# A change to a kernel

A Trainium2 kernel in raw Bass. Each change is traced through the code before it is run; then its result is given, and at the end why.

## The inputs

From the reference program:

~~~python
D_MODEL = 1024
BATCH = 1
SEQ = 512
DEPTH = 2
N_A_LAYERS = DEPTH // 2
N_B_LAYERS = DEPTH - N_A_LAYERS
CONV_WIDTH = 3
D_FF = 2816
N_HEADS = 8
QK_NOPE_DIM = 128
QK_ROPE_DIM = 64
V_HEAD_DIM = 128
Q_LORA_RANK = 512
KV_LORA_RANK = 256
ROPE_THETA = 10000.0
RMS_EPS = 1e-6
Q_BLOCK = 128
DEPTH_2 = 1
HEAD_DIM = 64
A_GROUPS = 4
A_WIDTH = A_GROUPS * HEAD_DIM
CHUNK = 128
B_HEADS = 6
B_WIDTH = B_HEADS * HEAD_DIM
DIL_PAIRS = ((128, 1), (512, 4), (2048, 16))
C_HEADS_PER_GROUP = 2
C_GROUPS = len(DIL_PAIRS)
C_HEADS = C_GROUPS * C_HEADS_PER_GROUP
C_WIDTH = C_HEADS * HEAD_DIM
C_DILATIONS = tuple(d for (w, d) in DIL_PAIRS for _ in range(C_HEADS_PER_GROUP))
N_OFFSETS = DIL_PAIRS[0][0] // DIL_PAIRS[0][1] + 1
MIX_WIDTH = A_WIDTH + B_WIDTH + C_WIDTH
IN_WIDTH = 2 * A_WIDTH + 3 * B_WIDTH + 3 * C_WIDTH
EPS = 1e-6
N_MOD = 6
_drawn_inputs = setup_inputs
def setup_inputs(seed=0):
    out = dict(first_inputs(seed))
    for name, value in second_inputs(seed + 1).items():
        if name != "x":
            out[name + "_2"] = value
    return out
def setup_inputs(seed=0):
    import zlib
    import numpy as np
    out = dict(_drawn_inputs(seed))
    spreads = {}
    factors = {'b_mix_norm': 8.0,
     'b_q_norm': 8.0,
     'kv_in_norm': 8.0,
     'kv_norm': 8.0,
     'ffn_norm': 2.939,
     'g_sgu_2': 5.374,
     'conv_b_2': 4.281,
     'b_sp_2': 2.811}
    for name, (base, spread) in spreads.items():
        noise = np.random.default_rng([zlib.crc32(name.encode()), seed]).standard_normal(out[name].shape)
        drawn = base * np.exp(spread * noise) if base else spread * noise
        out[name] = __import__('jax').numpy.asarray(drawn.astype(out[name].dtype))
    for name, factor in factors.items():
        out[name] = (out[name] * factor).astype(out[name].dtype)
    return out
~~~

## The kernel

This version passes the check below. Parts that the changes do not touch are left out, as marked.

~~~python
from contextlib import ExitStack
import numpy as np
import concourse.bass as bass
from concourse import mybir
F32 = mybir.dt.float32
F32R = mybir.dt.float32r
I32 = mybir.dt.int32
BF16 = mybir.dt.bfloat16
ACT = mybir.ActivationFunctionType
ALU = mybir.AluOpType
AX_X = mybir.AxisListType.X
P = 128
D = 1024
KD = D // P
S = 512
# ... lines 16 to 23 left out
MLA_SCALE = float((NOPE + ROPE) ** -0.5)
HD = 64
A_W, B_W, C_W = 256, 384, 384
GROUPS = A_W // HD
B_HEADS = B_W // HD
# ... lines 29 to 37 left out
LINE = 4 * S
# ... lines 39 to 49 left out
def const_layout():
    at, out = 0, {}
    for name, n in (("ident", P), ("ones", P), ("tri", P), ("causal_neg", P), ("strict", P),
# ... lines 53 to 82 left out
def build(nc, w_tiles, ada_tiles, c_in, x_in, vec_in, const_in, rope_in, mask_in, gsgu_in, wsp_in, pos_in, out):
# ... lines 84 to 86 left out
    V = vec_layout()
    C = const_layout()
    ctx = ExitStack()
    with ctx:
        def sb(name, shape, dt=F32, stack=ctx, align=32):
            return stack.enter_context(nc.sbuf_tensor(name, shape, dt, align_bytes=align))
        def sem(name):
            return ctx.enter_context(nc.semaphore(name))
        vec = sb("vec", [P, -(-V["width"] // 16) * 16])
        cst = sb("cst", [P, C["width"]])
        mask16 = sb("mask16", [P, 3, P], BF16)
# ... lines 98 to 102 left out
        X = sb("X", [P, KD, S], align=LINE)
        XH = sb("XH", [P, KD, S], F32R, align=LINE)
        XL = sb("XL", [P, KD, S], F32R, align=LINE)
# ... lines 106 to 117 left out
        st = ExitStack()
        CV = sb("CV", [P, KD, S], F32, st)
        MH = sb("MH", [P, KD, S], F32R, st, align=LINE)
        ML = sb("ML", [P, KD, S], F32R, st, align=LINE)
        st.close()
        st = ExitStack()
        HH = sb("HH", [P, FF, S], F32R, st, align=LINE)
        HL = sb("HL", [P, FF, S], F32R, st, align=LINE)
        st2 = ExitStack()
        TG = sb("TG", [P, S + 16], F32, st2)
        TU = sb("TU", [P, S + 16], F32, st2)
        CG = sb("CG", [P, S], F32, st2)
        CU = sb("CU", [P, S], F32, st2)
        st2.close()
        ada01 = sb("ada01", [P, 2, D], F32, st)
        st.close()
        ADA_SLOT = (ada01[:, 0, :], ada01[:, 1, :], trig[:, :, :].rearrange("p a b -> p (a b)"))
        crow = RAB[:, :, :].rearrange("p a b -> p (a b)")
        st = ExitStack()
        QXH = sb("QXH", [P, KD, S], F32R, st, align=LINE)
        QXL = sb("QXL", [P, KD, S], F32R, st, align=LINE)
        st.close()
        st = ExitStack()
        KN = sb("KN", [P, HEADS, S], F32, st)
        VT = sb("VT", [P, HEADS, S], F32, st)
        KR = sb("KR", [P, S], F32, st)
        QN = sb("QN", [P, HEADS, S], F32, st)
        QR = sb("QR", [P, HEADS // 2, S], F32, st)
        stat = sb("stat", [P, 4, 4 * HEADS], F32, st)
        st2 = ExitStack()
        CL = sb("CL", [P, KKV, S], F32, st2)
        CLH = sb("CLH", [P, KKV, S], F32R, st2, align=LINE)
        CLL = sb("CLL", [P, KKV, S], F32R, st2, align=LINE)
        QL = sb("QL", [P, KQ, S], F32, st2)
        st2.close()
        OH = sb("OH", [P, HEADS, S], F32R, st, align=LINE)
        OL = sb("OL", [P, HEADS, S], F32R, st, align=LINE)
        st.close()
        st = ExitStack()
        FT = sb("FT", [P, 12, S], F32, st)
        CB = sb("CB", [P, 4, S], F32, st)
# ... lines 159 to 165 stand in the diff
        PC = [sb(f"PC{i}", [P, S + 2 * P], F32, st) for i in range(2)]
        cstat = sb("cstat", [P, 4, 8], F32, st)
        st2 = ExitStack()
        VU = sb("VU", [P, 4, S], F32, st2)
        U = VU[:, :, A_W:S]
        VV = sb("VV", [P, 4, A_W], F32, st2)
        VN = sb("VN", [P, 4, A_W], F32, st2)
        vst = sb("vst", [P, 3, 4 * GROUPS], F32, st2)
        posi = sb("posi", [P, S], I32, st2)
        st2.close()
        st2 = ExitStack()
        ZB = [sb(f"ZB{i}", [P, 2, S], F32, st2) for i in range(6)]
        EB = [sb(f"EB{i}", [P, 2, S], F32, st2) for i in range(5)]
# ... lines 179 to 185 stand in the diff
        PB = [SQ[:, 0, :], SQ[:, 1, :], RA[:, :], RB[:, :]]
        SB = (4, 5, 2, 3)
        PS = ctx.enter_context(nc.psum_tensor("ps", [P, 8 * S], F32))
        ps = [PS[:, i * S:(i + 1) * S] for i in range(8)]
        MIXED = (ps[7], ps[4])
        s_in = {n: sem(f"s_in_{n}") for n in ("x0", "x1", "x2", "x3", "c", "vec", "const", "rope", "gsgu", "wsp", "mask", "pos")}
        s_raw = [sem(f"s_raw{i}") for i in range(RAW)]
# ... lines 193 to 216 left out
        s_dve = sem("s_dve")
# ... lines 218 to 253 left out
        s_y2l = sem("s_y2l")
        s_z = sem("s_z")
        s_zb = sem("s_zb")
        s_ln = sem("s_ln")
        s_sp = sem("s_sp")
        s_r = sem("s_r")
        s_wa = sem("s_wa")
# ... lines 261 to 266 stand in the diff
        s_cn = sem("s_cn")
        s_ct = sem("s_ct")
        s_cc = sem("s_cc")
        s_co = sem("s_co")
        s_fin = sem("s_fin")
        s_out = sem("s_out")
        block = ctx.enter_context(nc.Block())
        def vcol(name, i):
            first = V[name][0]
            return vec[:, first + i:first + i + 1] if isinstance(i, int) else vec[:, bass.ds(i + first, 1)]
        def cc(name):
            return cst[:, C[name][0]:C[name][0] + C[name][1]]
# ... lines 279 to 292 left out
        RB_AT = {n: i for i, n in enumerate((N_A, N_F0, N_KV, N_LK, N_F1))}
# ... lines 294 to 299 left out
        def pair_half(t, p, half):
            return t[:, 2 * p:2 * p + 2, half * 2 * P:(half + 1) * 2 * P]
        def by_head(bank):
            return bank[:, :].rearrange("p (g q) -> p g q", g=2)
        def block_a(a):
            return a // 8 * 2 + a % 2, a % 8 // 2
        STEPS_B = [(c, kb) for c in range(B_HEADS // 2) for kb in (3, 2, 1, 0)]
        BLOCKS_B = len(STEPS_B)
        KEYS_AT = N_TOK + 2 * (B_W // P)
        BESIDE = {KEYS_AT + 2 * i: i for i in range(3)}
# ... lines 310 to 318 stand in the diff
                self.eng, self.s, self.n, self.i, self.per = eng, s, 0, None, 0
            def enter(self, i, per):
                self.i, self.per, self.base = i, per, self.n
            def leave(self):
                assert self.n - self.base == self.per, (self.n - self.base, self.per)
                self.n, self.i = self.base, None
            def step(self, ins):
# ... lines 326 to 329 left out
            def link(self, ins):
                self.step(ins)
                self.wait()
# ... lines 333 to 347 left out
        def _(sp):
# ... lines 349 to 366 left out
            for t in range(RAW, NT):
# ... lines 368 to 379 left out
                if t == T0["DN0"] + 3 * KD + 2:
                    sp.wait_ge(s_ada, ADA * KD)
                    for half in range(2):
                        sp.dma_start(trig[:, half, :], rope_in[half]).then_inc(s_in["rope"], 16)
# ... lines 384 to 388 left out
        def _(pool):
# ... lines 390 to 395 left out
            def modulated(e):
                for k in range(1, KD, 2):
                    pool.wait_ge(s_xh, KD * e + k + 1)
                    nc.gpsimd.tensor_tensor(XL[:, k, :], MB[k % 4], f32(XH[:, k, :]), ALU.subtract)\
                        .then_inc(s_xlp, 1)
            def lo_tiles(first, end):
                start = -(-first // RAW) * RAW
                for t in range(first, min(start, end)):
# ... lines 404 to 420 left out
        def _(act):
# ... lines 422 to 437 left out
            def square(n, m, k, src):
                act.wait_ge(s_acc, m + (ACC0[n] - 1))
                nc.scalar.activation(SQ[:, k % 2, :], src, ACT.Square).then_inc(s_sq, 1)
# ... lines 441 to 575 left out
            for a in range(BLOCKS_A):
                L = (block_a(a)[1] + 1) * P
# ... lines 578 to 580 left out
                nc.scalar.activation(PB[a % 4][:, 0:L], ps[SB[a % 4]][:, 0:L], ACT.Exp,
                                     bias=stat[:, 1, a:a + 1], scale=MLA_SCALE,
# ... lines 583 to 594 left out
            act.dma_start(MK[:, :], mask_in.bitcast(BF16)).then_inc(s_in["mask"], 16)
# ... lines 596 to 599 left out
            def modulated(nb0, shift):
                for m in range(KD):
                    act.wait_ge(s_nb, nb0 + m + 1)
                    b = mod[:, shift * KD + m:shift * KD + m + 1]
                    if m % 2 == 0:
                        nc.scalar.activation(XH[:, m, :], MB[m % 4], ACT.Identity, bias=b).then_inc(s_xh, 1)
                    else:
                        ch.link(nc.scalar.activation(MB[m % 4], MB[m % 4], ACT.Identity, bias=b))
                        nc.scalar.activation(XH[:, m, :], MB[m % 4], ACT.Copy).then_inc(s_xh, 1)
            modulated(NB_M2, 0)
            def weight(b):
                N = S - STEPS_B[b][1] * P
                act.wait_ge(s_wa, b + 1)
                nc.scalar.activation(ZB[b % 6][:, :, 0:N], ZB[b % 6][:, :, 0:N], ACT.Exp).then_inc(s_w, 1)
            def pair_hi(c):
                act.wait_ge(s_bo, PAIR_END[c] + 1)
                nc.scalar.activation(XH[:, 2 + c, :], ps[BANK_B[c]][:, :], ACT.Copy).then_inc(s_y2h, 1)
            def log_part(b):
# ... lines 618 to 622 left out
                ch.link(nc.scalar.activation(E, ZB[b % 6][:, :, 0:N], ACT.Abs))
                ch.link(nc.scalar.activation(E, E, ACT.Exp, scale=-1.0))
                nc.scalar.activation(E, E, ACT.Ln, bias=1.0).then_inc(s_ln, 1)
            def stick(i):
                if 0 <= i - 1 < BLOCKS_B:
                    log_part(i - 1)
                if 0 <= i - 3 < BLOCKS_B:
                    weight(i - 3)
                if i - 5 in PAIR_END[:-1]:
                    pair_hi(PAIR_END.index(i - 5))
            for k in range(22):
# ... lines 634 to 641 left out
                    nc.scalar.activation(VV[:, :, :], VU[:, :, 0:A_W], ACT.Gelu_apprx_tanh).then_inc(s_gelu, 1)
                    nc.scalar.activation(U, U, ACT.Gelu_apprx_tanh).then_inc(s_gelu, 1)
                if k == 9:
                    act.wait_ge(s_vs, 1)
                    nc.scalar.activation(vst[:, 1, :], vst[:, 0, :], ACT.Sqrt, bias=epsc[:, 0:1], scale=1.0 / HD)\
                        .then_inc(s_vr, 1)
                if k == KEYS_AT:
                    nc.scalar.preload_act_table_set("natural_log_exp_and_others")
# ... lines 650 to 688 stand in the diff
            modulated(NB_F2, 3)
            up(2, "UP2", True)
            residual("DN2", 3, None, N_END)
            token_root(N_END)
        @block.vector
        def _(dve):
            ch = Chain(dve, s_dve)
            v = nc.vector
            v.memset(epsc[:, 0:1], EPS).then_inc(s_set, 1)
            def zero_pads():
                ch.step(v.memset(TG[:, 0:2], 0.0))
                ch.link(v.memset(TU[:, 0:2], 0.0))
# ... lines 701 to 705 left out
            def inverse(n, dst):
                dve.wait_ge(s_root, n + 1)
                v.reciprocal(dst[:, :], dst[:, :]).then_inc(s_rb, 1)
                dve.wait_ge(s_rb, RB_AT[n] + 1)
                ch.link(v.memset(acc[:, :], 0.0))
            def lo_half(dst_h, dst_l, src, g, done_h, sem_l):
                dve.wait_ge(*done_h)
                v.scalar_tensor_tensor(dst_l, src, g, f32(dst_h), ALU.mult, ALU.subtract).then_inc(sem_l, 1)
            def product(M, i=0, per=0):
                dve.wait_ge(s_pe, i * per + DONE_M[M])
            def adaln(n, i, k):
                for q in range(ADA):
                    a = i * (4 * ADA) + (ADA * (KD * n + k) + q)
                    dve.wait_ge(s_ada_in[q], i * 64 + 16 * (KD * n + k + 1))
                    dst = mod[:, a:a + 1] if isinstance(a, int) else mod[:, bass.ds(a, 1)]
                    w = ADA_SLOT[q]
                    v.scalar_tensor_tensor(w, w, 1.0, crow, ALU.mult, ALU.mult, accum_out=dst).then_inc(s_ada, 1)
            def early_sums(n):
                at_end = APART.index(n)
                dve.wait_ge(s_early, 2 + at_end)
                if n == N_FIN:
                    ch.link(v.tensor_scalar(nt[:, 6, :], ps[5][:, 0:4], D * EPS, None, ALU.add))
                    ch.link(v.scalar_tensor_tensor(nt[:, 7, :], nt[:, 6, :], EPS, ps[5][:, 4:8], ALU.mult, ALU.add))
                else:
                    ch.link(v.tensor_copy(nt[:, 6, :], ps[5][:, 0:4]))
# ... lines 731 to 733 left out
            def residual(phase, tiles_per_m, e, gname, n, gate=None, modulation=None, second=False, then=None):
                per = 4 * tiles_per_m
                def body(i):
                    for k in range(4):
# ... lines 738 to 741 left out
                        bank = ps[M % 4][:, :]
                        if gate is None:
                            ins = v.tensor_tensor(at(X, m), bank, at(X, m), ALU.add)
                        else:
                            g = gm[:, gate, m:m + 1] if isinstance(m, int) else \
                                gm[:, gate, :][:, bass.ds(m, 1)]
                            ins = v.scalar_tensor_tensor(at(X, m), bank, g, at(X, m), ALU.mult, ALU.add)
                        ins.then_inc(s_ev, 1)
                        if gname:
                            lo_half(at(XH, m), at(XL, m), at(X, m), vcol(gname, m), (s_xh, m + (KD * e + 1)), s_xl)
                        if n in APART and m == KD - 1:
# ... lines 753 to 755 left out
                            continue
# ... lines 757 to 762 left out
            def conv(dst, src, w, j, chunks, last):
                ch.link(v.tensor_scalar(dst, src[:, 2:S + 2], vcol(w, j + 2 * chunks), None, ALU.mult))
                ch.link(v.scalar_tensor_tensor(dst, src[:, 1:S + 1], vcol(w, j + chunks), dst, ALU.mult, ALU.add))
                last(v.scalar_tensor_tensor(dst, src[:, 0:S], vcol(w, j), dst, ALU.mult, ALU.add))
# ... lines 767 to 770 left out
            def up(f, phase, deferred):
                w = f"ffn_conv{f}"
                zero_pads()
                def evict(M, i, pad):
                    product(M, i, 4)
                    if deferred:
                        ins = v.tensor_tensor(pad[:, 2:S + 2], ps[M % 4][:, :], rb[:, :], ALU.mult)
# ... lines 778 to 780 left out
                def older_taps(dst, src, j, n, last):
                    dve.wait_ge(s_tap, n)
                    ch.link(v.scalar_tensor_tensor(dst[:, :], src[:, 1:S + 1], vcol(w, j + 2 * FF), dst[:, :],
                                                   ALU.mult, ALU.add))
                    last(v.scalar_tensor_tensor(dst[:, :], src[:, 0:S], vcol(w, j), dst[:, :], ALU.mult, ALU.add))
# ... lines 786 to 788 left out
                def body(i):
                    for j in range(2):
# ... lines 791 to 799 left out
                        older_taps(CU, TU, jj + FF, taps + 2, ch.link)
                        dve.wait_ge(s_sg, jj + (FF * f + 1))
                        if deferred:
                            ins = v.tensor_tensor(CU[:, :], CU[:, :], CG[:, :], ALU.mult)
                        else:
                            ins = v.scalar_tensor_tensor(CU[:, :], CU[:, :], vcol("conv_b", jj + FF), CG[:, :],
# ... lines 806 to 809 left out
            ch.link(v.memset(acc[:, :], 0.0))
# ... lines 811 to 816 left out
            def a_ch(i):
                for k in range(2):
                    for half, dst in enumerate((CG, CU)):
                        M = M0["A_CH"] + 2 * k + half
                        product(M, i, 4)
                        v.tensor_tensor(dst[:, :], ps[M % 4][:, :], rb[:, :], ALU.mult).then_inc(s_ev, 1)
# ... lines 823 to 855 left out
            def rope(M, dst, scale=1.0):
# ... lines 857 to 865 left out
                v.tensor_tensor(dst, RA[:, :], RB[:, :], ALU.add).then_inc(s_qk, 1)
            def take(aux, dst):
                dve.wait_ge(s_aux, aux + 1)
                v.tensor_copy(dst, ps[5 + aux % 2][:, :].rearrange("p (n f) -> p n f", n=4)).then_inc(s_auxev, 1)
# ... lines 870 to 940 left out
            v.tensor_copy(mask16[:, 0, :], cc("ident")).then_inc(s_m16, 1)
            v.tensor_copy(mask16[:, 1, :], cc("causal_neg")).then_inc(s_m16, 1)
            v.tensor_copy(mask16[:, 2, :], cc("strict_neg")).then_inc(s_m16, 1)
# ... lines 944 to 947 left out
            for a in range(BLOCKS_A + 3):
                if a < BLOCKS_A:
                    L = (block_a(a)[1] + 1) * P
# ... lines 951 to 955 left out
                if 0 <= b:
                    L = (block_a(b)[1] + 1) * P
# ... lines 958 to 971 left out
            for half in range(2):
                v.memset(rbl[:, half * (S // 2):(half + 1) * (S // 2)], 0.0).then_inc(s_acc2, 1)
# ... lines 974 to 992 left out
            def modulated(e, nb0, row, shift, r):
                for m in range(KD + 1):
# ... lines 995 to 1002 left out
                    if k >= 0 and k % 2 == 0:
                        dve.wait_ge(s_xh, KD * e + k + 1)
                        v.scalar_tensor_tensor(XL[:, k, :], MB[k % 4],
# ... lines 1006 to 1012 left out
            two_pi = 2.0 * np.pi
# ... lines 1014 to 1018 left out
            def positions():
                dve.wait_ge(s_in["pos"], 16)
                ch.link(v.tensor_copy(rbl[:, :], posi[:, :]))
                ch.link(v.tensor_scalar(rbl[:, :], rbl[:, :], vcol("inv_freq", 0), None, ALU.mult))
            def angle(dst, quarter):
                ch.link(v.tensor_scalar(acc[:, :], rbl[:, :], 1.0 / two_pi, quarter, ALU.mult, ALU.add))
                ch.link(v.tensor_scalar(acc[:, :], acc[:, :], magic, None, ALU.add))
                ch.link(v.tensor_scalar(acc[:, :], acc[:, :], -magic, None, ALU.add))
                ch.link(v.scalar_tensor_tensor(dst[:, :], acc[:, :], -part1, rbl[:, :], ALU.mult, ALU.add))
                ch.link(v.scalar_tensor_tensor(dst[:, :], acc[:, :], -part2, dst[:, :], ALU.mult, ALU.add))
                ch.link(v.scalar_tensor_tensor(dst[:, :], acc[:, :], -part3, dst[:, :], ALU.mult, ALU.add))
                ch.link(v.tensor_scalar(dst[:, :], dst[:, :], quarter * two_pi, limit, ALU.add, ALU.min))
                v.tensor_scalar(dst[:, :], dst[:, :], -limit, None, ALU.max).then_inc(s_arg, 1)
            def in_tile(k):
                M = M0["IN2F"] + k - N_TOK
                if k in (3, 7):
                    first, dst = ((M0["IN2"], VU), (M0["IN2"] + 4, CB))[k // 4]
                    for n in range(4):
                        product(first + n)
                        v.tensor_copy(dst[:, n, :], ps[(first + n) % 4][:, :]).then_inc(s_ev, 1)
# ... lines 1039 to 1042 left out
                elif k < KEYS_AT:
                    product(M)
                    v.tensor_scalar(FT[:, k - N_TOK + 6, :], ps[M % 4][:, :], QK_SCALE if k < N_TOK + 3 else 1.0, None,
                                    ALU.mult).then_inc(s_ev, 1)
                else:
                    if k == KEYS_AT:
                        dve.wait_ge(s_trig, 2)
                    rope(M, FT[:, k - KEYS_AT, :], scale=QK_SCALE if k < KEYS_AT + 3 else 1.0)
            def by_group(t):
                return t.rearrange("p n (g c) -> p (n g) c", g=GROUPS)
            def v_squares():
                dve.wait_ge(s_gelu, 1)
                ch.link(v.tensor_tensor(VN[:, :, :], VV[:, :, :], VV[:, :, :], ALU.mult))
                v.reduce_sum(vst[:, 0, :], by_group(VN[:, :, :]), AX_X).then_inc(s_vs, 1)
            def v_norm():
                dve.wait_ge(s_vr, 1)
                ch.link(v.reciprocal(vst[:, 2, :], vst[:, 1, :]))
                ch.link(v.tensor_tensor(by_group(VN[:, :, :]), by_group(VV[:, :, :]),
                                        vst[:, 2, :].unsqueeze(2).to_broadcast([P, 4 * GROUPS, HD]), ALU.mult))
# ... lines 1062 to 1064 left out
            def gating():
                dve.wait_ge(s_mixed, 1)
                dve.wait_ge(s_gelu, 2)
                for g in range(GROUPS):
                    last = v.scalar_tensor_tensor(
                        YA[:, :, g * HD:(g + 1) * HD],
                        MIXED[g // 2][:, (g % 2) * 256:(g % 2) * 256 + 256].rearrange("p (n c) -> p n c", n=4),
                        vcol("b_sp", g), U[:, :, g * HD:(g + 1) * HD], ALU.add, ALU.mult)
# ... lines 1073 to 1084 left out
            def exponent(b):
                kb = STEPS_B[b][1]
                N = S - kb * P
                Z = ZB[b % 6][:, :, 0:N]
                dve.wait_ge(s_r, b + 1)
                v.tensor_tensor(Z, Z, both(BANK_R, kb * P, S), ALU.subtract).then_inc(s_wa, 1)
            def pair_lo(c):
                dve.wait_ge(s_y2h, 2 + c + 1)
                v.tensor_tensor(XL[:, 2 + c, :], ps[BANK_B[c]][:, :], f32(XH[:, 2 + c, :]), ALU.subtract)\
                    .then_inc(s_y2l, 1)
            def stick(i):
                if 0 <= i - 2 < BLOCKS_B:
                    softplus(i - 2)
                if 0 <= i - 3 < BLOCKS_B:
                    exponent(i - 3)
                if i < BLOCKS_B:
                    logits(i)
                if i - 6 in PAIR_END[:-1]:
                    pair_lo(PAIR_END.index(i - 6))
            for k in range(22):
# ... lines 1105 to 1116 left out
                if k == 5:
                    angle(RB, 0.25)
                    ch.link(v.memset(acc[:, :], 0.0))
                if k == 8:
                    v_squares()
                if k == 10:
                    v_norm()
                if k == 14:
# ... lines 1125 to 1145 stand in the diff
                    for c in range(A_W // P):
# ... lines 1147 to 1170 stand in the diff
            token_inverse(N_F2)
            ch.link(v.memset(acc[:, :], 0.0))
            dve.wait_ge(s_bc, 4)
            modulated(E_F2, NB_F2, 1, 3, ps[4])
            up(2, "UP2", False)
            residual("DN2", 3, None, None, N_END, gate=3)
            whole_sums(N_END)
# ... lines 1178 to 1183 left out
        def _(pe):
            mm = nc.tensor.matmul
# ... lines 1186 to 1193 left out
            def dot(bank, t, blk, xh, xl, first, last):
                h = WH[t % SPL][:, blk * P:(blk + 1) * P]
                lo = WL[t % SPL][:, blk * P:(blk + 1) * P]
                mm(bank, h, xh, start=first, stop=False)
                mm(bank, h, xl, start=False, stop=False)
                return mm(bank, lo, xh, start=False, stop=last)
            def wide(t, M, i=0, per=0, before=None, src=(XH, XL), ready=True, within=None):
# ... lines 1201 to 1203 left out
                for k in range(KD):
                    if before:
                        before(k)
                    last = dot(ps[M % 4][:, :], t, k, src[0][:, k, :], src[1][:, k, :], k == 0, k == KD - 1)
# ... lines 1208 to 1210 left out
            def two_tiles(t, M, before):
# ... lines 1212 to 1215 left out
                for j, k in ((0, 0), (0, 1), (1, 0), (0, 2), (1, 1), (0, 3), (0, 4), (1, 2), (0, 5), (1, 3), (0, 6),
# ... lines 1217 to 1219 left out
                    last = dot(ps[(M + j) % 4][:, :], t + j, k, XH[:, k, :], XL[:, k, :], k == 0, k == KD - 1)
# ... lines 1221 to 1227 left out
            def sum_squares(n):
                pe.wait_ge(s_acc, ACC0[n + 1])
                mm(ps[4][:, :], cc("ones"), acc[:, :], start=True, stop=True).then_inc(s_ssum, 1)
            def token_squares(src, col, bank=ps[4], signal=s_ssum):
                for n in range(4):
                    last = mm(bank[:, col + n:col + n + 1], src[:, n * P:(n + 1) * P], cc("ones")[:, 0:1],
                              start=True, stop=True)
                last.then_inc(signal, 1)
            def spread(count, bank, row):
                pe.wait_ge(s_dg, count)
                for n in range(4):
                    last = mm(bank[:, n * P:(n + 1) * P], nt[:, row, n:n + 1].to_broadcast([P, P]), cc("ident"),
# ... lines 1240 to 1253 left out
            def out_product(phase, src, ready):
                def body(i):
                    for k in range(4):
                        wide(T0[phase] + k, M0[phase] + k, i, 4, ready if k == 0 else None, src)
                repeat(pe, KD // 4, body)
            out_product("A_OUT", (MH, ML), lambda k: pe.wait_ge(s_yl, k + 1))
            def up(f, phase, e, n):
                def body(i):
                    start = isinstance(i, int)
                    for k in range(4):
# ... lines 1264 to 1267 left out
                        if start and n is None and k < 2:
                            if k == 0:
                                two_tiles(T0[phase], M0[phase], inputs(e))
                            continue
# ... lines 1272 to 1299 left out
                    last = nc.tensor.transpose(ps[5 + aux % 2][:, n * P:(n + 1) * P], AT[:, aux % 2, n::4], cc("ident"))
# ... lines 1301 to 1355 left out
            for t in range(6):
                tile_ready(T0["UQ"] + t)
                for j in range(2):
                    M = M0["UQ"] + 2 * t + j
                    bank_free(M)
                    for k in range(KQ):
                        if t == 0 and j == 0:
                            pe.wait_ge(s_ll, KKV + k + 1)
                        last = dot(ps[M % 4][:, :], T0["UQ"] + t, KQ * j + k, XH[:, k, :], XL[:, k, :],
# ... lines 1365 to 1369 left out
            for a in range(BLOCKS_A + 4):
                if a < BLOCKS_A and a % 2 == 0:
                    for c in (a, a + 1):
                        h, qb = block_a(c)
                        L, bank = (qb + 1) * P, ps[SB[c % 4]]
                        if c >= 4:
                            pe.wait_ge(s_p, c - 3)
                        mm(bank[:, 0:L], QN[:, h, qb * P:L], KN[:, h, 0:L], start=True, stop=False)
                        mm(bank[:, L - P:L], mask16[:, 0, :], mask16[:, 1, :], start=False, stop=False,
                           skip_group_check=True)
                    for c in (a, a + 1):
                        h, qb = block_a(c)
                        L, half, bank = (qb + 1) * P, h % 2 * HD, ps[SB[c % 4]]
                        mm(bank[:, 0:L], QR[half:half + HD, h // 2, qb * P:L], KR[half:half + HD, 0:L],
                           start=False, stop=True).then_inc(s_s, 1)
                b = a - 2
                if 0 <= b < BLOCKS_A:
# ... lines 1387 to 1389 left out
                    for kb in range(block_a(b)[1] + 1):
                        last = nc.tensor.transpose(ps[6 + b % 2][:, kb * P:(kb + 1) * P],
                                                   PB[b % 4][:, kb * P:(kb + 1) * P], cc("ident"))
                    last.then_inc(s_pt, 1)
                b = a - 4
                if 0 <= b:
# ... lines 1396 to 1400 left out
                    for kb in range(qb + 1):
                        last = mm(ps[qb // 2][:, at_q:at_q + P], VT[:, h, kb * P:(kb + 1) * P],
                                  AT[:, b % 2, kb * P:(kb + 1) * P], start=kb == 0, stop=kb == qb)
# ... lines 1404 to 1418 left out
            def gated():
                pe.wait_ge(s_ya, 1)
                for c in range(A_W // P):
                    for n in range(4):
                        last = nc.tensor.transpose(ps[2 + c][:, n * P:(n + 1) * P], YA[:, n, c * P:(c + 1) * P],
                                                   cc("ident"))
                    last.then_inc(s_aux, 1)
            def stick(i):
                if 0 <= i - 3 < BLOCKS_B:
                    suffix_sums(i - 3)
                if i < BLOCKS_B:
                    products(i)
                if 0 <= i - 4 < BLOCKS_B:
                    values(i - 4)
            def products(b):
                c, kb = STEPS_B[b]
                N = S - kb * P
# ... lines 1436 to 1439 left out
                for i in range(2):
                    half = i * HD
                    mm(ps[BANK_Z[i]][:, 0:N], FT[half:half + HD, 9 + c, kb * P:(kb + 1) * P],
                       FT[half:half + HD, 6 + c, kb * P:S], start=True, stop=True)
                for i in range(2):
                    last = mm(ps[BANK_Z[i]][:, 0:P], mask16[:, 0, :], mask16[:, 2, :], start=False, stop=True,
                              skip_group_check=True)
                last.then_inc(s_z, 1)
            def suffix_sums(b):
                kb = STEPS_B[b][1]
                N = S - kb * P
                pe.wait_ge(s_sp, b + 1)
                if b > 0:
                    pe.wait_ge(s_wa, b)
                for i in range(2):
                    bank = ps[BANK_R[i]]
                    if kb < 3:
                        mm(bank[:, (kb + 1) * P:S], cc("strict"), EB[(b - 1) % 5][:, i, 0:N - P], start=False, stop=True,
                           skip_group_check=True)
                    last = mm(bank[:, kb * P:S], cc("tri"), EB[b % 5][:, i, 0:N], start=kb == 3, stop=True,
                              skip_group_check=True)
                last.then_inc(s_r, 1)
            def values(b):
                c, kb = STEPS_B[b]
                N = S - kb * P
                pe.wait_ge(s_w, b + 1)
                if b == 8:
                    pe.wait_ge(s_y2l, 2)
                for i in range(2):
                    half = i * HD
                    last = mm(ps[BANK_B[c]][half:half + HD, kb * P:S],
                              BV[:, kb, (2 * c + i) * HD:(2 * c + i + 1) * HD], ZB[b % 6][:, i, 0:N],
# ... lines 1472 to 1493 stand in the diff
                if k in (0, 4):
                    token_group(T0["IN2"] + k, M0["IN2"] + k, 4, S, block_of, inputs(E_M2) if k == 0 else None)
                elif k in (8, 9):
                    wide(T0["IN2R"] + k - 8, M0["IN2R"] + k - 8)
                elif k >= N_TOK:
                    wide(T0["IN2F"] + k - N_TOK, M0["IN2F"] + k - N_TOK)
                if k in (9, 10):
                    turn(k - 9, M0["IN2R"] + k - 9)
                if k == 12:
                    pe.wait_ge(s_ws, 1)
                    pe.wait_ge(s_vn, 1)
                    for g in range(GROUPS):
                        last = mm(MIXED[g // 2][:, (g % 2) * 256:(g % 2) * 256 + 256]
                                  .rearrange("p (n c) -> p n c", n=4),
                                  WS[:, g, :], VN[:, :, g * HD:(g + 1) * HD], start=True, stop=True)
                    last.then_inc(s_mixed, 1)
                if k == KEYS_AT:
                    pe.wait_ge(s_ev, M0["IN2F"] + KEYS_AT - N_TOK)
                if k in BESIDE:
                    stick(BESIDE[k])
            stick(len(BESIDE))
# ... lines 1515 to 1560 stand in the diff
            token_squares(acc, 0, ps[5], s_early)
            pe.wait_ge(s_sq, SQ0[N_F2 + 1])
            token_squares(SQ[:, 1, :], 0)
            spread(3, ps[4], 4)
            up(2, "UP2", E_F2, None)
            down(2, "DN2")
            pe.wait_ge(s_acc, ACC0[N_END + 1])
            token_squares(acc, 0, ps[5], s_early)
# ... lines 1569 to 1571 left out
def constants():
    C = const_layout()
    i = np.arange(P)
    c = np.zeros((P, C["width"]), np.float32)
    def put(name, a):
        c[:, C[name][0]:C[name][0] + C[name][1]] = a
    put("ident", i[:, None] == i[None, :])
    put("ones", 1.0)
    put("tri", i[:, None] >= i[None, :])
    put("causal_neg", np.where(i[None, :] <= i[:, None], 0.0, NEG))
    put("strict", i[:, None] < i[None, :])
    put("strict_neg", np.where(i[:, None] < i[None, :], 0.0, NEG))
    inv = (1.0 / (np.float32(THETA) ** (np.arange(0, ROPE, 2, dtype=np.float32) / np.float32(ROPE)))).astype(np.float32)
    ang = np.arange(S, dtype=np.float32)[:, None] * inv[None, :]
    row = i % 32
    sign = np.where(i % 64 < 32, 1.0, -1.0).astype(np.float32)
    rope = np.stack([np.cos(ang).T[row], np.sin(ang).T[row] * sign[:, None]]).astype(np.float32)
    inv2 = (np.float32(THETA) ** (-np.arange(0, HD, 2, dtype=np.float32) / np.float32(HD))).astype(np.float32)
    mask1 = np.zeros((P, 4, S), np.float32)
    k = np.arange(S)
    for r in range(4):
        q = r + 4 * i
        d = q[:, None] - k[None, :]
# ... lines 1595 to 1601 stand in the diff
    from concourse.bass_utils import run_bass_kernel_spmd as _run
    a = {k: np.asarray(v) for k, v in inputs.items()}
    const, rope, mask, inv2, sign = constants()
    def chunks(v):
        v = v.reshape(-1, P)
        return v.T
    V = vec_layout()
    parts = {
# ... lines 1610 to 1618 left out
    vec = np.ascontiguousarray(np.concatenate([parts[n] for n in V if n != "width"], axis=1))
    assert vec.shape == (P, V["width"])
    def tiles(w, cols=None):
        w = w if cols is None else w[:, cols]
        kc, n = w.shape[0] // P, w.shape[1] // P
        t = w.reshape(kc, P, n, P).transpose(2, 0, 1, 3)
        if kc > BLK:
            pad = -kc % BLK
            t = np.concatenate([t, np.zeros((n, pad, P, P), t.dtype)], axis=1)
        t = t.reshape(-1, BLK, P, P).transpose(0, 2, 1, 3)
        return t.reshape(-1, P, TILE)
    def rows_first(w, cols, width):
        w = w[:, cols]
        per = BLK * P // width
        t = w.reshape(-1, per, P, w.shape[1] // width, width).transpose(3, 0, 2, 1, 4)
        return t.reshape(-1, P, TILE)
    def interleave(*starts):
        firsts, n = starts[:-1], starts[-1]
        return np.concatenate([np.arange(f + j * P, f + (j + 1) * P) for j in range(n) for f in firsts])
    hw = np.arange(NOPE + ROPE)
    uq_cols = np.concatenate([h * (NOPE + ROPE) + hw[NOPE:] for h in range(HEADS)]
                             + [h * (NOPE + ROPE) + hw[:NOPE] for h in range(HEADS)])
    dkv_cols = np.concatenate([np.arange(KV_LORA + ROPE), KV_LORA + np.arange(ROPE)])
    offs = np.cumsum([0, A_W, A_W, B_W, B_W, B_W, C_W, C_W, C_W])
    a_u, a_v, b_q, b_k, b_v, c_q, c_k, c_v = [np.arange(offs[i], offs[i + 1]) for i in range(8)]
    ukv_w = np.arange(HEADS * (NOPE + VD)).reshape(HEADS, 2, P)
    in2_rows = np.concatenate([a_v, a_u, c_v[:P], b_v])
    in2_cols = np.concatenate([b_q, b_k, c_q, c_k])
    up_cols = interleave(0, D_FF, FF)
    w_all = np.ascontiguousarray(np.concatenate([
        tiles(a["a_w_in"][0], interleave(D, 2 * D, KD)), tiles(a["a_w_in"][0], np.arange(D)),
        tiles(a["a_w_out"][0]), tiles(a["ffn_w_up"][0], up_cols), tiles(a["ffn_w_down"][0]),
        tiles(a["w_dkv"], dkv_cols), tiles(a["b_w_dq"][0]), tiles(a["w_ukv"], ukv_w[:, 0].reshape(-1)),
        rows_first(a["w_ukv"], ukv_w[:, 1].reshape(-1), S), tiles(a["b_w_uq"][0], uq_cols),
# ... lines 1653 to 1658 left out
    arrays = {
        "w_tiles": w_all, "ada_tiles": np.ascontiguousarray(a["w_ada_2"][0].T).reshape(6 * KD, P, D),
        "c_in": np.ascontiguousarray(np.broadcast_to(a["c_2"][0], (P, D))),
        "x_in": np.ascontiguousarray(a["x"][0].T.reshape(KD, P, S).transpose(1, 0, 2)),
        "vec_in": vec, "const_in": const, "rope_in": rope, "mask_in": mask,
        "gsgu_in": np.ascontiguousarray(np.broadcast_to(a["g_sgu_2"][0], (P, A_W))),
        "wsp_in": np.ascontiguousarray(a["w_sp_2"][0].transpose(2, 0, 1)),
        "pos_in": np.ascontiguousarray(np.broadcast_to(a["positions_2"][0], (P, S))),
# ... lines 1667 to 1674 left out
    return np.ascontiguousarray(got.transpose(1, 0, 2).reshape(D, S).T)[None]
~~~

## The check

Each version is built for the chip and then run in the instruction-level simulator with its race detector on. The run must end, and the outputs must be finite and agree with the reference within bounds. A version can fail by a data race, a semaphore race, a deadlock, NaN or inf, wrong values, a read of memory that it has not written, or a refusal by the build. The simulator fills memory that was never written with NaN and refuses most reads of bytes that still belong to an earlier tile.

## Change 1, to the kernel above

~~~diff
--- before.py
+++ after.py
@@ -159,7 +159,7 @@
         CV0, BV = CB[:, :, 0:P], CB[:, :, P:S]
         CV12 = sb("CV12", [P, 4, 2 * P], F32, st)
         WS = sb("WS", [P, GROUPS, P], F32, st)
-        MK = sb("MK", [P, 4 * S + 2 * P], BF16, st)
+        MK = sb("MK", [P, 5 * S], BF16, st)
         st2 = ExitStack()
         YA = sb("YA", [P, 4, A_W], F32, st2)
         st2.close()
@@ -179,7 +179,7 @@
         st2.close()
         st2 = ExitStack()
         PC += [sb(f"PC{i}", [P, S + 2 * P], F32, st2) for i in (2, 3)]
-        PCT = [sb(f"PCT{i}", [P, S + 2 * P], F32, st2) for i in range(4)]
+        PCT = sb("PCT", [P, 4, S + 2 * P], F32, st2)
         st2.close()
         st.close()
         MB = (AT[:, 0, :], SQ[:, 0, :], AT[:, 1, :], SQ[:, 1, :])
@@ -261,6 +261,7 @@
         s_w = sem("s_w")
         s_bo = sem("s_bo")
         s_cz = sem("s_cz")
+        s_near = sem("s_near")
         s_cm = sem("s_cm")
         s_cp = sem("s_cp")
         s_crs = sem("s_crs")
@@ -310,9 +311,10 @@
         BANK_Z, BANK_R, BANK_B = (4, 5), (6, 7), (0, 1, 2)
         def both(banks, a, b):
             return PS[:, banks[0] * S:(banks[1] + 1) * S].rearrange("p (c s) -> p c s", s=S)[:, :, a:b]
-        BANKS_Z, BANKS_T, BANK_C = (0, 3), 5, (7, 2)
-        def two_banks(first):
-            return PS[:, first * S:first * S + S + 2 * P]
+        BANKS_Z, BANK_T, BANK_C = (3, 0), 6, 7
+        def unit(u):
+            first = BANKS_Z[u // 2 % 2] * S + u % 2 * (S + 2 * P)
+            return PS[:, first:first + S + 2 * P]
         PAIR_END = [4 * c + 3 for c in range(B_HEADS // 2)]
         class Chain:
             def __init__(self, eng, s):
@@ -650,39 +652,38 @@
                 if k in BESIDE:
                     stick(BESIDE[k])
             def class_hi(r):
-                act.wait_ge(s_co, 2 * r + 2)
+                act.wait_ge(s_co, r + 1)
                 nc.scalar.activation(XH[:, 5:8, r::4],
-                                     ps[BANK_C[r % 2]][:, 0:3 * P].rearrange("p (c q) -> p c q", c=3),
+                                     ps[BANK_C][:, 0:3 * P].rearrange("p (c q) -> p c q", c=3),
                                      ACT.Copy).then_inc(s_y2h, 1)
             def window_exp(u):
+                act.wait_ge(s_cm, u // 2 * 2 + 2)
                 if u >= 4:
-                    act.wait_ge(s_ct, u - 3)
-                act.wait_ge(s_cm, u + 1)
-                nc.scalar.activation(PC[u % 4][:, :], two_banks(BANKS_Z[u % 2]), ACT.Exp, bias=cstat[:, 1, u:u + 1],
+                    act.wait_ge(s_ct, 3 * (u // 2) - 3)
+                nc.scalar.activation(PC[u % 4][:, :], unit(u), ACT.Exp, bias=cstat[:, 1, u:u + 1],
                                      accum_out=cstat[:, 2, u:u + 1]).then_inc(s_cp, 1)
             def window_norm(u):
                 act.wait_ge(s_crs, u + 1)
                 nc.scalar.activation(PC[u % 4][:, :], PC[u % 4][:, :], ACT.Copy, scale=cstat[:, 3, u:u + 1])\
                     .then_inc(s_cn, 1)
             for b in range(len(BESIDE), BLOCKS_B + 3):
+                if b == BLOCKS_B + 2:
+                    window_exp(0)
                 stick(b)
                 if b == 5:
                     for c in range(A_W // P):
                         act.wait_ge(s_aux, AUX_YA + c + 1)
                         nc.scalar.activation(XH[:, c, :], ps[2 + c][:, :], ACT.Copy).then_inc(s_y2h, 1)
-            window_exp(0)
+            pair_hi(B_HEADS // 2 - 1)
             window_exp(1)
             window_norm(0)
             window_norm(1)
-            pair_hi(B_HEADS // 2 - 1)
             for r in range(1, 4):
                 for u in (2 * r, 2 * r + 1):
                     window_exp(u)
                 for u in (2 * r, 2 * r + 1):
                     window_norm(u)
-                if r >= 2:
-                    class_hi(r - 2)
-            class_hi(2)
+                class_hi(r - 1)
             class_hi(3)
             residual("OUT2", 1, None, N_F2)
             token_root(N_F2)
@@ -1125,21 +1126,26 @@
                     gating()
             def class_lo(r):
                 dve.wait_ge(s_y2h, 5 + r + 1)
-                v.tensor_tensor(XL[:, 5:8, r::4], ps[BANK_C[r % 2]][:, 0:3 * P].rearrange("p (c q) -> p c q", c=3),
+                v.tensor_tensor(XL[:, 5:8, r::4], ps[BANK_C][:, 0:3 * P].rearrange("p (c q) -> p c q", c=3),
                                 f32(XH[:, 5:8, r::4]), ALU.subtract).then_inc(s_y2l, 1)
             def window_max(u):
                 dve.wait_ge(s_cz, u + 1)
-                ch.link(v.reduce_max(cstat[:, 0, u:u + 1], two_banks(BANKS_Z[u % 2]), AX_X))
+                ch.link(v.reduce_max(cstat[:, 0, u:u + 1], unit(u), AX_X))
                 v.tensor_scalar(cstat[:, 1, u:u + 1], cstat[:, 0, u:u + 1], -1.0, None, ALU.mult)\
                     .then_inc(s_cm, 1)
             def window_sum(u):
                 dve.wait_ge(s_cp, u + 1)
                 v.reciprocal(cstat[:, 3, u:u + 1], cstat[:, 2, u:u + 1]).then_inc(s_crs, 1)
-            def window_copy(u):
-                dve.wait_ge(s_ct, u + 1)
-                if u >= 4:
-                    dve.wait_ge(s_co, u - 3)
-                v.tensor_copy(PCT[u % 4][:, :], two_banks(BANKS_T)).then_inc(s_cc, 1)
+            def window_copy(r, part):
+                dve.wait_ge(s_ct, 3 * r + part + 1)
+                if part == 0 and r >= 2:
+                    dve.wait_ge(s_co, r - 1)
+                u = r % 2 * 2
+                if part < 2:
+                    dst, src = PCT[:, u + part, 0:S], ps[BANK_T]
+                else:
+                    dst, src = PCT[:, u:u + 2, S:S + 2 * P], ps[BANK_T].rearrange("p (h s) -> p h s", h=2)
+                v.tensor_copy(dst, src).then_inc(s_cc, 1)
             for b in range(len(BESIDE) + 1, BLOCKS_B + 3):
                 stick(b)
                 if b == 6:
@@ -1147,24 +1153,25 @@
                         dve.wait_ge(s_y2h, c + 1)
                         v.tensor_tensor(XL[:, c, :], ps[2 + c][:, :], f32(XH[:, c, :]), ALU.subtract)\
                             .then_inc(s_y2l, 1)
-            window_max(0)
-            window_max(1)
+                if b == BLOCKS_B + 1:
+                    window_max(0)
+                    window_max(1)
+            pair_lo(B_HEADS // 2 - 1)
             window_sum(0)
             window_sum(1)
-            pair_lo(B_HEADS // 2 - 1)
             for r in range(4):
+                window_copy(r, 0)
                 if r < 3:
                     window_max(2 * r + 2)
                     window_max(2 * r + 3)
-                window_copy(2 * r)
+                window_copy(r, 1)
                 if r < 3:
                     window_sum(2 * r + 2)
-                window_copy(2 * r + 1)
+                window_copy(r, 2)
                 if r < 3:
                     window_sum(2 * r + 3)
-                if r >= 2:
-                    class_lo(r - 2)
-            class_lo(2)
+                if r > 0:
+                    class_lo(r - 1)
             class_lo(3)
             residual("OUT2", 1, None, None, N_F2, gate=2, then=T0["UP2"] + 1)
             whole_sums(N_F2)
@@ -1472,22 +1479,24 @@
                               start=kb == 3, stop=True, skip_group_check=True)
                 last.then_inc(s_bo, 1)
             def window_logits(r):
-                for first in BANKS_Z:
-                    mm(ps[first], mask16[:, 0, :], MK[:, r * S:(r + 1) * S], start=True, stop=False,
+                first = BANKS_Z[r % 2]
+                for bank, mask in ((first, r), (first + 1, 4), (first + 2, r)):
+                    mm(ps[bank], mask16[:, 0, :], MK[:, mask * S:(mask + 1) * S], start=True, stop=False,
                        skip_group_check=True)
-                    mm(ps[first + 1][:, 0:2 * P], mask16[:, 0, :], MK[:, 4 * S:4 * S + 2 * P], start=True, stop=False,
-                       skip_group_check=True)
-                for i, first in enumerate(BANKS_Z):
-                    half = i * HD
-                    mm(ps[first], FT[half:half + HD, 0, r::4], FT[half:half + HD, 3, :], start=False, stop=True,
-                       skip_group_check=True)
-                for g in (1, 2):
-                    for i, first in enumerate(BANKS_Z):
-                        half = i * HD
-                        last = mm(ps[first + 1][:, (g - 1) * P:g * P], FT[half:half + HD, g, r::4],
-                                  FT[half:half + HD, 3 + g, r::4], start=False, stop=True, skip_group_check=True)
-                        if g == 2:
-                            last.then_inc(s_cz, 1)
+                def far_keys(h):
+                    return mm(ps[first + 2 * h], FT[h * HD:(h + 1) * HD, 0, r::4], FT[h * HD:(h + 1) * HD, 3, :],
+                              start=False, stop=True, skip_group_check=True)
+                def near_keys(h, g):
+                    at_g = h * 2 * P + (g - 1) * P
+                    return mm(ps[first + 1][:, at_g:at_g + P], FT[h * HD:(h + 1) * HD, g, r::4],
+                              FT[h * HD:(h + 1) * HD, 3 + g, r::4], start=False, stop=True, skip_group_check=True)
+                near_keys(0, 1)
+                far_keys(1)
+                near_keys(0, 2).then_inc(s_near, 1)
+                far_keys(0).then_inc(s_cz, 1)
+                pe.wait_ge(s_near, r + 1)
+                near_keys(1, 1)
+                near_keys(1, 2).then_inc(s_cz, 1)
             def block_of(n):
                 return slice(n * P, (n + 1) * P)
             for k in range(n_in):
@@ -1515,46 +1524,54 @@
             pe.wait_ge(s_ev, M0["OUT2"])
             gated()
             for b in range(len(BESIDE) + 1, BLOCKS_B + 4):
-                if b == BLOCKS_B + 2:
+                if b == BLOCKS_B + 1:
+                    suffix_sums(b - 3)
                     pe.wait_ge(s_qk, 1 + HEADS // 2 + 2 * (C_W // P))
                     pe.wait_ge(s_in["mask"], 16)
                     pe.wait_ge(s_zb, BLOCKS_B)
-                    pe.wait_ge(s_y2l, 4)
+                    window_logits(0)
+                    values(b - 4)
+                    continue
                 stick(b)
-                if b == BLOCKS_B + 2:
-                    window_logits(0)
-            def window_turn(u):
-                pe.wait_ge(s_cn, u + 1)
-                if u >= 1:
-                    pe.wait_ge(s_cc, u)
-                for n in range(6):
-                    last = nc.tensor.transpose(ps[BANKS_T + n // 4][:, n % 4 * P:(n % 4 + 1) * P],
-                                               PC[u % 4][:, n * P:(n + 1) * P], cc("ident"))
+            def window_turn(r, part):
+                if part < 2:
+                    pe.wait_ge(s_cn, 2 * r + part + 1)
+                if r + part > 0:
+                    pe.wait_ge(s_cc, 3 * r + part)
+                for n in range(4):
+                    u = 2 * r + part if part < 2 else 2 * r + n // 2
+                    if part < 2:
+                        at_n = part * 2 * P + n * P
+                    else:
+                        at_n = (1 - n // 2) * S + n % 2 * P
+                    last = nc.tensor.transpose(ps[BANK_T][:, n * P:(n + 1) * P], PC[u % 4][:, at_n:at_n + P], cc("ident"))
                 last.then_inc(s_ct, 1)
             def window_values(r):
-                pe.wait_ge(s_cc, 2 * r + 2)
-                pe.wait_ge(s_y2l, 4 + r)
-                dst, units = ps[BANK_C[r % 2]], ((2 * r, 0), (2 * r + 1, HD))
+                pe.wait_ge(s_cc, 3 * r + 3)
+                pe.wait_ge(s_y2l, 5 + r)
+                dst, units = ps[BANK_C], ((r % 2 * 2, 0), (r % 2 * 2 + 1, HD))
                 for kb in range(4):
                     for u, half in units:
                         mm(dst[half:half + HD, 0:P], CV0[:, kb, half:half + HD],
-                           PCT[u % 4][:, kb * P:(kb + 1) * P], start=kb == 0, stop=kb == 3, skip_group_check=True)
+                           PCT[:, u, kb * P:(kb + 1) * P], start=kb == 0, stop=kb == 3, skip_group_check=True)
                 for g in (1, 2):
                     for u, half in units:
                         last = mm(dst[half:half + HD, g * P:(g + 1) * P],
                                   CV12[:, r, (g - 1) * P + half:(g - 1) * P + half + HD],
-                                  PCT[u % 4][:, (3 + g) * P:(4 + g) * P], start=True, stop=True,
+                                  PCT[:, u, (3 + g) * P:(4 + g) * P], start=True, stop=True,
                                   skip_group_check=True)
-                        if g == 2:
-                            last.then_inc(s_co, 1)
+                last.then_inc(s_co, 1)
             for r in range(4):
+                window_turn(r, 0)
                 if r < 3:
-                    pe.wait_ge(s_cp, 2 * r + 2)
+                    pe.wait_ge(s_y2l, 5)
+                    if r > 0:
+                        pe.wait_ge(s_cp, 2 * r)
                     window_logits(r + 1)
-                window_turn(2 * r)
+                window_turn(r, 1)
                 if r > 0:
                     window_values(r - 1)
-                window_turn(2 * r + 1)
+                window_turn(r, 2)
             window_values(3)
             out_product("OUT2", (XH, XL), lambda k: pe.wait_ge(s_y2l, 5 if k < 5 else 9))
             pe.wait_ge(s_acc, ACC0[N_F2 + 1])
@@ -1595,7 +1612,7 @@
         mask1[:, r, :] = np.where((d >= 0) & (d < N_OFFSETS), 0.0, NEG)
     d = i[:, None] - i[None, :]
     mask2 = np.concatenate([np.where(d >= 0, 0.0, NEG), np.where((d >= 0) & (d % 4 == 0), 0.0, NEG)], 1)
-    mask = np.concatenate([mask1.reshape(P, 4 * S), mask2], 1).astype(np.float32)
+    mask = np.concatenate([mask1.reshape(P, 4 * S), mask2, mask2], 1).astype(np.float32)
     return c, rope, (mask.view(np.uint32) >> 16).astype(np.uint16), inv2[row][:, None], sign[:, None]
 def kernel(**inputs):
     import concourse.bacc as _bacc
~~~

### Trace

1. Hunks in order.
- MK grows from 2304 to 2560 bf16 columns per partition, 512 bytes more.
- PCT becomes one [P, 4, 768] F32 tensor in place of four.
- `s_near` is added.
- `BANKS_Z = (3, 0)`, `BANK_T = 6`, `BANK_C = 7`; `unit(u)` replaces `two_banks`.
- ACT: `class_hi` waits, `window_exp` waits, `window_exp(0)` moved into the loop at b = 14, `pair_hi(2)` moved.
- DVE: `window_max` on `unit(u)`, `window_copy(r, part)`, both maxes moved to b = 13, `pair_lo(2)` moved.
- PE: `window_logits` rewritten, called at b = 13; `window_turn` in three parts; `window_values` with one `s_co` per r.
- Host: the mask holds mask2 twice.

2. Geometry of `unit`. `unit(0)` starts at 3*512 and covers 768 columns: bank 3 and bank 4 columns 0-255. `unit(1)` starts at 1536+768 = 2304: bank 4 columns 256-511 and bank 5. Units 2 and 3 split banks 0, 1 and 2 likewise, so the middle bank is shared. Writers: `far_keys(h)` writes `ps[first + 2 * h]`, and `near_keys(h, g)` writes bank first+1 at h*256+(g-1)*128. Unit 0 is far then near; unit 1 is near then far. All 768 columns are filled.

3. Is the mask right? Bank first+1 takes `MK[:, 4*S:5*S]`, which is mask2, mask2 (256 columns each), matching near g = 1, 2 of both heads. Host width is 2048+512 = 2560, which equals MK. The declaration of `mask_in` is left out.

4. Is there space? The stack `st` holds FT 24576, CB 8192, CV12 4096, WS 2048, MK 5120, PC0/1 6144, cstat 128, then ZB+EB 45056: 95360 bytes. The HH/HL stack holds 2*45056 (FF = 2816/128 = 22) plus 8320, which is 98432. The peak is elsewhere, so the growth costs nothing. The MK tail was already inside QN head 4 (43008-45056 in that stack) and remains there.

5. Are old tenants of the window buffers finished? PC2/PC3 and PCT overlay ZB0 to ZB4. PCT is first written by `window_copy(0, 0)` after `s_ct` 1, raised by a transpose behind `values(11)` on PE, whose matmuls complete in order. PC2 is written after `s_cm` 4, behind `window_logits(1)`, also after `values(11)`. PC0 overlays YA, whose reader `gated()` precedes the logits. Closed.

6. Banks reused. `window_logits(0)` writes 3, 4, 5. Banks 4 and 5 were BANK_Z: `pe.wait_ge(s_zb, BLOCKS_B)`. Bank 3 held the second gated tile, read by DVE; `values(8)` waited `s_y2l` 2 already. `window_logits(1)` writes 0, 1, 2 after `pe.wait_ge(s_y2l, 5)`: two gated tiles plus three pair_lo. Bank 6 and bank 7 were BANK_R; `window_turn(0, 0)` follows `s_cn` 1, behind ACT's `weight(11)`, hence `s_wa` 12. Closed.

7. Do two row tiles meet in one bank? `near_keys(0, ·)` contracts partitions 0-63 and `near_keys(1, ·)` 64-127, both into bank first+1. `pe.wait_ge(s_near, r + 1)` holds the second pair until `near_keys(0, 2)` completes. Far keys write other banks. Closed for PE against PE.

8. What orders DVE against PE in bank first+1? The order is `near_keys(0, 2).then_inc(s_near, 1)`, `far_keys(0).then_inc(s_cz, 1)`, wait on `s_near`, `near_keys(1, 1)`, `near_keys(1, 2).then_inc(s_cz, 1)`. For r = 0, `s_cz` is 1 after `far_keys(0)`. DVE runs `dve.wait_ge(s_cz, u + 1)`, for u = 0 a wait for 1, then `reduce_max` over `unit(0)`, which reads bank 4 columns 0-255. At that moment `near_keys(1, 1)` and `near_keys(1, 2)` may still be writing bank 4 columns 256-511, on all four quadrants. Does anything make either side wait? PE waits only on its own `s_near`; DVE waits only for 1. Nothing orders them.

The bytes are disjoint, but the Trainium skill's PSUM page states that a TensorE write and a VectorE read in one bank and quadrant at once collide even at disjoint columns, and that guarding must be by bank. The reduce reads bank 3 first, so in time the overlap may be narrow or absent, but that is timing, not an order. The case recurs for u = 2 (`s_cz` 3, bank 1), u = 4 and u = 6. In the removed code each unit had its own two banks, so waiting for u+1 sufficed.

9. ACT against DVE in the shared bank: `window_exp(u)` waits `s_cm` for `u // 2 * 2 + 2`, so both maxes are done and both `s_cz` counts have come. That side closes.

10. Counts. `s_co` rises once per r: `class_hi(r)` waits r+1. `window_values(r)` waits `s_cc` 3r+3 and `s_y2l` 5+r, so class_lo(r-1) has read bank 7. PCT slots r%2*2 are rewritten at r = 2 after `s_co` 1 and at r = 3 after 2. `window_exp(4)` waits `s_ct` 3, all of r = 0; `window_exp(6)` waits 6. Logits(2) waits `s_cp` 2, logits(3) 4. Closed.

11. Deadlock? DVE's maxes at b = 13 follow `exponent(10)`, which needs `s_r` 11, raised by `suffix_sums(10)` before the logits. ACT `window_exp(0)` waits for these maxes, then `weight(11)` waits `s_wa` 12 from DVE b = 14, which needs `s_r` 12 from PE b = 14. PE's `values(9)` needs `s_w` 10, already given by ACT at b = 12. For r = 1, `class_hi(0)` needs values(0), after `window_turn(1, 1)`, which needs `s_cn` 4 and `s_cc` 4, both produced earlier. For r = 3, values(2) needs `s_y2l` 7 from class_lo(1), at the end of DVE r = 2. No cycle.

12. Indices of turns: part 0 takes PC columns 0-511 of the even unit, part 1 columns 256-767 of the odd one, part 2 columns 512-767 and 0-255. `window_copy` places them at 0:512 and 512:768 of PCT, as `window_values` reads. Values agree.

13. Weighing. Buffers, counts, indices and space close. The one open place is step 8: VectorE's first read of a shared bank is released while TensorE still has two writes into it. The forecast is a PSUM bank conflict; a pass remains possible if only overlapping bytes or actual timing are compared.

Verdict before the run: it fails with a data race (chance of passing: 36 in 100).

### Result

The version failed with a data race.

~~~text
PsumBankConflict: PSUM bank conflict (core 0): DVE READ(ps) and the earlier PE WRITE(ps) both use PSUM bank 4, partitions 0-31, and nothing orders them: the earlier instruction is PE instruction #5490 and engine DVE is only synchronized with PE instructions through #5488.
Prior Instruction I-9436 :  PE Matmult out=[dt.float32@ps_set+2432:[[4096, 128], [1, 128]]] in=[dt.float32@FT_set+395776:[[6144, 64], [4, 128]], dt.float32@FT_set+394240:[[6144, 64], [4, 128]]] start_tensor_calc=False stop_tensor_calc=True tile_size=(64, 128) tile_position=(64, 0)  update:S[s_cz]++1
Current Instruction I-5011 : DVE TensorReduce wait:S[s_cz]>=1 out=[dt.float32@cstat_set:[[32, 128], [1, 1]]] in=[dt.float32@ps_set+1536:[[4096, 128], [1, 768]]] op=AluOpType.max axis=AxisListType.X  update:S[s_dve]++1
~~~

## Trying a fix

Step 8 found this. PE #5490, with output at ps+2432, is `near_keys(1, 2)`: bank 4, column 384, row tile (64, 0). DVE's I-5011 is `window_max(0)` over `unit(0)`, released by `s_cz` >= 1 and therefore synchronized only through #5488. Even units must wait for the pair's second count.

~~~diff
--- before.py
+++ after.py
@@ -1130,5 +1130,5 @@
                                 f32(XH[:, 5:8, r::4]), ALU.subtract).then_inc(s_y2l, 1)
             def window_max(u):
-                dve.wait_ge(s_cz, u + 1)
+                dve.wait_ge(s_cz, u // 2 * 2 + 2)
                 ch.link(v.reduce_max(cstat[:, 0, u:u + 1], unit(u), AX_X))
                 v.tensor_scalar(cstat[:, 1, u:u + 1], cstat[:, 0, u:u + 1], -1.0, None, ALU.mult)\
~~~

Both maxes of a pair now wait for 2r+2, the count raised by `near_keys(1, 2)`, the last write into the shared bank; u = 0, 2, 4 and 6 are all covered. PE reaches that count waiting only on its own `s_near`, so no cycle arises, and the next logits follow the maxes through `s_y2l` or `s_cp`. The remaining risk is a second fault hidden behind this one, in the overlaid buffers or reused banks, whose recount closes. Chance of passing: 85 in 100.

The patched version passed the check.

The pass confirms that `s_cz` 2r+2 orders both maxes behind `near_keys(1, 2)`. This cures the fault. It gives up the even unit's max running beside `near_keys(1, ·)`; the count on `far_keys(0)` now releases no wait alone. The forecast's "waiting only on its own `s_near`" holds only between the two counts: the logits also wait on `s_qk`, `s_zb`, `s_y2l` and, later, `s_cp`. The patched version was not run on a chip.

## Why change 1 failed

The Trainium skill's PSUM page gives the rule: two engines must be ordered by bank and quadrant, not by address.

Before the change, `BANKS_Z` was (0, 3) and each unit had two banks to itself. The count `u + 1` came after the last matmul into them, so the same wait was enough.

On a chip, the page says that a collision raises an error and mostly spoils the read. Whether the accesses overlap in time was not run; the reduce reads bank 3 first.

The trace in hindsight. The forecast was right, and so was its cause: step 8 decided it.

The byte sums 95360 and 98432, the window slots, and the `s_cc`, `s_ct` and `s_co` counts agree with the code on a recount.

The doubt in step 13, whether the check compares only bytes or timing, is settled: it refuses unordered use of a bank at disjoint columns. The patched version's pass is consistent with steps 9 to 12. Step 3 left the declaration of `mask_in` open, and step 4's finding that the peak is elsewhere rests partly on left-out lines. The trace named no second fault, and the patched version showed none.

To carry over. When a change packs two units into a shared PSUM bank, check that each access by another engine is ordered, after or before, against every matmul into that bank on the same quadrants, not only against those that fill its own columns.
